# A change to a kernel

A Trainium2 kernel in raw Bass. Each change is traced through the code before it is run; then its result is given, and at the end why.

## The inputs

From the reference program:

~~~python
D_MODEL = 1024
BATCH = 1
SEQ = 512
DEPTH = 2
DEC_BATCH = 1
DEC_SEQ = 32
PAST_LEN = 512
CHUNK = 64
EPS = 1e-6
N_AB = (DEPTH + 1) // 2
N_C = DEPTH // 2
H_A = D_MODEL // 256
DK_A = 128
DV_A = 128
CONV_W = 4
A_QK = H_A * DK_A
A_V = H_A * DV_A
CONV_DIM = 2 * A_QK + A_V
H_B = D_MODEL // 256
HD_B = 128
B_W = H_B * HD_B
FOX_QBLK = 128
HQ_C = D_MODEL // 64
HKV_C = HQ_C // 4
G_C = HQ_C // HKV_C
HD_C = 64
WINDOW = 128
NB_C = WINDOW // CHUNK
H_X = 4
HD_X = 128
MEM_LEN = 256
D_FF = 4 * D_MODEL
AB_IN = CONV_DIM + A_V + 2 * H_A + 3 * B_W + H_B
AB_MIX = A_V + B_W
C_IN = (HQ_C + 2 * HKV_C) * HD_C
C_MIX = HQ_C * HD_C
kernel_name = 'hybrid_stream_gdn_fox_swa_step'
~~~

The reference program's inputs, by name, type and shape:

~~~text
x_prompt: float32 [1, 512, 1024]
mem_prompt: float32 [1, 256, 1024]
x_sample: float32 [1, 32, 1024]
state_gdn: float32 [1, 1, 4, 128, 128]
state_gdn_conv: float32 [1, 1, 3, 1536]
cache_fox_k: float32 [1, 1, 512, 4, 128]
cache_fox_v: float32 [1, 1, 512, 4, 128]
cache_fox_logf: float32 [1, 1, 512, 4]
cache_swa_k: float32 [1, 1, 128, 4, 64]
cache_swa_v: float32 [1, 1, 128, 4, 64]
cache_mem_k: float32 [2, 1, 256, 4, 128]
cache_mem_v: float32 [2, 1, 256, 4, 128]
g_mix: float32 [2, 1024]
w_in_ab: float32 [1, 1024, 3596]
conv_w_a: float32 [1, 4, 1536]
a_log_a: float32 [1, 4]
dt_bias_a: float32 [1, 4]
onorm_g_a: float32 [1, 128]
f_bias_b: float32 [1, 4]
w_out_ab: float32 [1, 1024, 1024]
w_in_c: float32 [1, 1024, 1536]
sinks_c: float32 [1, 16]
w_out_c: float32 [1, 1024, 1024]
g_mem: float32 [2, 1024]
w_xkv: float32 [2, 1024, 1024]
g_cross: float32 [2, 1024]
w_xq: float32 [2, 1024, 512]
w_xo: float32 [2, 512, 1024]
g_mlp: float32 [2, 1024]
w_up: float32 [2, 1024, 4096]
w_down: float32 [2, 4096, 1024]
g_final: float32 [1024]
~~~

## The kernel

This version passes the check below. Parts that the changes do not touch are left out, as marked.

~~~python
import concourse.bass as bass
from concourse import mybir
from contextlib import ExitStack
def build_program(nc, t):
    f32, f32r = mybir.dt.float32, mybir.dt.float32r
    ALU, ACT, AX = mybir.AluOpType, mybir.ActivationFunctionType, mybir.AxisListType
    D = t["x_prompt"].shape[2]
    NPT = t["x_prompt"].shape[1]
    NS = t["x_sample"].shape[1]
    N = NPT + NS
    HALF = N // 2
    KT = D // 128
    H = t["state_gdn"].shape[2]
    HD = 128
# ... lines 15 to 22 left out
    MEM = t["mem_prompt"].shape[1]
    DFF = t["w_up"].shape[2]
    NB = DFF // D
    TT = NPT // 128
# ... lines 27 to 29 left out
    TOK = [(j, 128 * j, 128) for j in range(TT)] + [(TT, NPT, NS)]
    UPAD = PAD + NPT + PAD + NS
    GATES = 3 * H
    LIN = {}
    order = [("in_a", 8, 2), ("in_b", 6, 2)]
# ... lines 35 to 40 left out
    DRAINED = {}
    for name, panels, tpp in order:
        LIN[name] = (p, q, panels, tpp)
        DRAINED[name] = d
        p, q, d = p + panels, q + panels * tpp, d + panels * tpp // (2 if name[:3] == "mlp" else 1)
    PANELS = p
    def last_tile(name):
# ... lines 48 to 53 stand in the diff
    STORES_TOTAL = 2 + 2 * NTOK + 2 + 2 + 4 + 4 + NTOK
    ctx = ExitStack()
    with ctx:
        def sem(name):
            return ctx.enter_context(nc.semaphore(name))
        cursor = [(nc.sbuf_base + 31) // 32 * 32]
        def place(name, shape, dt=f32, at=None):
            size = 4
            for n in shape[1:]:
                size *= n
            size = (size + 31) // 32 * 32
            if at is None:
                at = cursor[0]
                cursor[0] += size
            return nc.alloc_sbuf_tensor_at(name, shape, dt, offset=at)
        x = place("x", [128, KT, N])
        xh_at = cursor[0]
        xh = place("xh", [128, KT, N], f32r)
        xl_at = cursor[0]
        xl = place("xl", [128, KT, N], f32r)
        stage = [place(f"stage{s}", [128, 2048]) for s in range(2)]
        wh = [place(f"wh{s}", [128, 2048], f32r) for s in range(2)]
        wl = [place(f"wl{s}", [128, 2048], f32r) for s in range(2)]
        rstd = place("rstd", [128, N])
        acc_at = cursor[0]
        acc = place("acc", [128, N])
        sq_at = cursor[0]
        sq = place("sq", [128, 2, N])
        probs = place("probs", [128, 3, N], at=acc_at)
        ident = place("ident", [128, 128])
        ones = place("ones", [128, 128])
# ... lines 85 to 98 left out
        eps_col = place("eps_col", [128, 1])
# ... lines 100 to 105 left out
        mem_ss = place("mem_ss", [128, 2])
        mem_rs = place("mem_rs", [128, 2])
        ARENA = cursor[0]
        peak = [ARENA]
        def arena(*parts):
            out, at = [], ARENA
            for part in parts:
                name, shape = part[0], part[1]
                dt = part[2] if len(part) > 2 else f32
                out.append(place(name, shape, dt, at=at))
                size = 4
                for n in shape[1:]:
                    size *= n
                at += (size + 31) // 32 * 32
            peak[0] = max(peak[0], at)
            return out
# ... lines 122 to 129 left out
        size = 4 * KT * GATES
# ... lines 131 to 137 left out
        at = ARENA + 4 * (NCONV * UPAD + H * N)
        at = (at + 31) // 32 * 32
        ka_at = at
# ... lines 141 to 147 left out
        def more(name, shape, dt=f32):
# ... lines 149 to 154 left out
        G = more("G", [128, NTOK, GATES])
# ... lines 156 to 158 left out
        peak[0] = max(peak[0], after_gates[0])
        gat = [ka_at]
        def gbuf(name, shape):
            b = place(name, shape, f32, at=gat[0])
            size = 4
# ... lines 164 to 172 left out
        S = gbuf("S", [128, 3, H, 128])
# ... lines 174 to 189 stand in the diff
        y_rows, yT = arena(("y_rows", [128, NTOK, D]), ("yT", [128, KT, N]))
        assert peak[0] <= nc.sbuf_usable_end, (peak[0], nc.sbuf_usable_end)
        LP = ctx.enter_context(nc.psum_tensor("LP", [128, 4, 512], f32))
        MP = ctx.enter_context(nc.psum_tensor("MP", [128, 4, 512], f32))
        def column(row):
            return cols[:, row:row + 1]
        def gain(norm, k):
            return column(norm * KT + k)
# ... lines 198 to 203 left out
        product_done = sem("product_done")
        drained = sem("drained")
        x_loaded, par_loaded, mask_done = sem("x_loaded"), sem("par_loaded"), sem("mask_done")
        param_turned, param_ready = sem("param_turned"), sem("param_ready")
        x_turned, x_done = sem("x_turned"), sem("x_done")
        sq_ready, sq_used, xh_ready, xs_ready = sem("sq_ready"), sem("sq_used"), sem("xh_ready"), sem("xs_ready")
        stat_done, rstd_ready = sem("stat_done"), sem("rstd_ready")
        act_step, dve_step, pe_step = sem("act_step"), sem("dve_step"), sem("pe_step")
        stored = sem("stored")
        relu_ready, hh_ready, hsq_ready, h_ready, down_mul = (sem("relu_ready"), sem("hh_ready"),
                                                              sem("hsq_ready"), sem("h_ready"), sem("down_mul"))
# ... lines 215 to 218 left out
        tr_ready, pt_ready, o_ready, oh_ready, ol_ready = (sem("tr_ready"), sem("pt_ready"), sem("o_ready"),
                                                           sem("oh_ready"), sem("ol_ready"))
# ... lines 221 to 224 left out
        mem_loaded, mem_act, mem_dve, mem_pe = sem("mem_loaded"), sem("mem_act"), sem("mem_dve"), sem("mem_pe")
# ... lines 226 to 228 left out
        arena_free = sem("arena_free")
        rows_pe, rows_act = sem("rows_pe"), sem("rows_act")
        head_sq, head_sum, head_ln, head_exp, head_mul = (sem("head_sq"), sem("head_sum"), sem("head_ln"),
                                                          sem("head_exp"), sem("head_mul"))
# ... lines 233 to 235 left out
        s_zero, low_done = sem("s_zero"), sem("low_done")
# ... lines 237 to 327 left out
        STORES = [0]
        block = ctx.enter_context(nc.Block())
# ... lines 330 to 342 left out
        def _(sp):
# ... lines 344 to 366 left out
            def first_pair(name, kt=KT):
                src = loads_of(name)
                load(0, src(0), kt, LIN[name][0])
                load(1, src(1), kt, LIN[name][0] + 1)
            def rest(name, kt=KT):
                p0, _, panels, _ = LIN[name]
                src = loads_of(name)
                if panels > 2:
                    with sp.Fori(1, panels // 2) as i:
                        load(0, src(2 * i), kt, p0 + 2 * i)
                        load(1, src(2 * i + 1), kt, p0 + 2 * i + 1)
            def product(name, kt=KT):
                first_pair(name, kt)
                rest(name, kt)
            def mlp(l):
                p0 = LIN[f"mlp{l}"][0]
                up_v = t["w_up"][l].rearrange("(k p) n -> p k n", p=128)
                dn_v = t["w_down"][l].rearrange("(k p) n -> p k n", p=128)
                with sp.Fori(0, NB) as b:
                    for i in range(4):
# ... lines 387 to 402 stand in the diff
                mlp(l)
            first_pair("in_a")
            sp.wait_ge(x_done, KT)
            w = t["w_in_ab"][0].rearrange("(k p) n -> p k n", p=128)
            sp.dma_start(w_gate[:, :, 0:2 * H], w[:, :, 16 * 128:16 * 128 + 2 * H]).then_inc(gate_in, 16)
# ... lines 408 to 411 left out
            p0 = LIN["in_b"][0]
# ... lines 413 to 415 left out
            first_pair("out0")
            sp.wait_ge(product_done, LIN["out0"][1])
# ... lines 418 to 429 stand in the diff
        def _(pool):
            n = [0]
            def step(inst):
                inst.then_inc(mask_done, 1)
                n[0] += 1
                pool.wait_ge(mask_done, n[0])
# ... lines 436 to 465 left out
            for n_, s in enumerate(LEVELS):
                part = level[:, n_, :].rearrange("p (b r c) -> p b r c", r=2, c=s)[:, :, 1, :]
# ... lines 468 to 471 left out
            with pool.Fori(0, PANELS // 2) as i:
                for s in range(2):
                    pool.wait_ge(w_hi, 2 * i + s + 1)
                    pool.tensor_tensor(wl[s][:, :], stage[s][:, :], wh[s][:, :].bitcast(f32), ALU.subtract
# ... lines 476 to 510 stand in the diff
                    with pe.Fori(1, panels // 2) as i:
                        one_pair(name, i, X, None, kt, halves)
            def product(name, X, ready, kt=KT, halves=TOKENS, after_first=None):
                one_pair(name, 0, X, ready, kt, halves, after_first)
                rest(name, X, kt, halves)
            def stat(n):
                def go():
                    pe.wait_ge(sq_used, KT * (n + 1))
                    if n:
                        pe.wait_ge(rstd_ready, n)
                    for half, (a, b) in enumerate(TOKENS):
                        mm = pe.matmul(MP[:, half, 0:HALF], ones[:, :], acc[:, a:b], start=True, stop=True)
                    mm.then_inc(stat_done, 1)
                return go
            XS = (xh, xl)
            def attention(name, also=lambda i: None):
                u0, count = GROUP[name]
                def scores(u):
                    U = UNITS[u]
# ... lines 530 to 581 left out
            for k in range(KT):
                if k >= 2:
                    pe.wait_ge(x_done, k - 1)
                for j, a, P in TOK:
                    mm = pe.transpose(LP[:, 2 * (k % 2) + j // TT, (a % NPT):(a % NPT) + P],
                                      x_rows[0:P, j, 128 * k:128 * k + 128], ident[0:P, 0:P])
# ... lines 588 to 594 stand in the diff
            for k in range(KT):
                for n_, (w, X) in enumerate(((wgh, xh), (wgh, xl), (wgl, xh))):
# ... lines 597 to 650 left out
            pe.wait_ge(drained, last_tile("in_b"))
# ... lines 652 to 745 left out
            def recurrence(name, j):
# ... lines 747 to 772 left out
                else:
                    if j and c == 0:
                        pe.wait_ge(rec_act, j)
                    for h in range(H):
                        o = MP[:, 2, P * h + c * C:P * h + c * C + C]
                        pe.matmul(o, S[:, old, h, :], qe[:, par, h, r], start=True, stop=False, skip_group_check=True)
                        mm = pe.matmul(o, vnew[r, h, :], AT[r, par, h, r], start=False, stop=True,
                                       skip_group_check=True)
                mm.then_inc(rec_pe, 1)
            for j in range(NTOK + 1):
                for what in delta_order(j):
# ... lines 784 to 786 left out
                        recurrence(what[1], j - 1)
# ... lines 788 to 819 stand in the diff
                        mm = pe.transpose(LP[:, h // 2, 256 * (h % 2) + 128 * c:256 * (h % 2) + 128 * c + 128],
# ... lines 821 to 828 stand in the diff
                mlp(l)
            def mlp_block(l, b, after_first):
                P_ = LIN[f"mlp{l}"][0] + 8 * b
                relus, downs = KT * NB * l + KT * b, DRAINED[f"mlp{l}"] + KT * b
                def free(k):
                    if k < 2:
                        return drained, downs - 1 + k
# ... lines 836 to 851 stand in the diff
                mm = pe.transpose(LP[:, 0, 128 * c:128 * c + 128], kc_rows[:, 128 * c:128 * c + 128], ident[:, :])
# ... lines 853 to 876 left out
        def _(act):
            n = [0]
            def step(inst):
                inst.then_inc(act_step, 1)
                n[0] += 1
            def settled():
                act.wait_ge(act_step, n[0])
# ... lines 884 to 886 left out
            def split(s, need):
                act.wait_ge(w_loaded[s], need)
                act.copy(wh[s][:, :], stage[s][:, :]).then_inc(w_hi, 1)
            def splits(p0, t0, tpp, i):
# ... lines 891 to 909 stand in the diff
                dst = rstd[:, :].rearrange("p (a n) -> p a n", a=2)
                step(act.activation(dst, src, ACT.Ln, bias=eps_col[:, :], scale=1.0 / D))
                settled()
                if squared:
                    act.activation(rstd[:, :], rstd[:, :], ACT.Exp, scale=-1.0).then_inc(rstd_ready, 1)
                else:
                    act.activation(rstd[:, :], rstd[:, :], ACT.Exp, scale=-0.5).then_inc(rstd_ready, 1)
            def attention(name, also=lambda i: None):
                u0, count = GROUP[name]
                def exps(u):
                    U = UNITS[u]
# ... lines 921 to 943 left out
                def high(u):
                    U = UNITS[u]
# ... lines 946 to 955 left out
            act.preload_act_table_set("natural_log_exp_and_others")
# ... lines 957 to 963 stand in the diff
            act.wait_ge(gate_in, 16 * 3)
# ... lines 965 to 975 left out
            act.activation(Gb[:, :, 0:H], Gb[:, :, 0:H], ACT.Exp, scale=-1.0).then_inc(gate_act, 1)
# ... lines 977 to 979 left out
# ... lines 980 to 990 stand in the diff
                        act.wait_ge(turn_pe, j + 1)
                        act.copy(row, MP[0:P, j % 4, :]).then_inc(turn_act, 1)
                    for j, a, P in TOK:
                        row = k_out[:, j, :] if j < TT else k_out_s[:, :]
                        act.wait_ge(turn_act, j + 1)
                        dst = t["o_p_fox_k"][0, 0, a:a + P] if j < TT else t["o_s_fox_k"][0, 0]
# ... lines 997 to 1038 left out
                        act.wait_ge(drained, last_tile("in_b"))
# ... lines 1040 to 1116 left out
            store(t["o_p_gdn_state"][0, 0].rearrange("h k v -> k h v"), S[:, 0, :, :])
# ... lines 1118 to 1123 stand in the diff
                if 1 <= h <= H:
                    head_rstd(2 * H + h - 1, 1.0 / HD)
                if h >= 2:
# ... lines 1127 to 1148 stand in the diff
                settled()
                for i, o in ((0, "o_p_mem_k"), (1, "o_p_mem_v")):
                    store(t[o][l, 0].rearrange("(c p) h d -> p c (h d)", p=128), kv_n[:, :, 512 * i:512 * i + 512])
# ... lines 1152 to 1165 stand in the diff
                    for m in range(2):
                        k = 2 * i + m
                        T = t0 + 16 * b + k
                        hcount = KT * NB * l + KT * b + k
                        act.wait_ge(product_done, T + 1)
                        if not (isinstance(hcount, int) and hcount < 2):
                            act.wait_ge(hsq_ready, hcount - 1)
                            act.wait_ge(hh_ready, hcount - 1)
                        act.activation(rel[:, k % 2, :].rearrange("p (a n) -> p a n", a=2),
                                       LP[:, 2 * (k % 2):2 * (k % 2) + 2, 0:HALF], ACT.Relu).then_inc(relu_ready, 1)
                        act.wait_ge(relu_ready, hcount + 1)
# ... lines 1177 to 1197 stand in the diff
            act.copy(kcT[:, :, :].rearrange("p c n -> p (c n)"), LP[:, 0, 0:256]).then_inc(cc_act, 1)
            for j, a, P in TOK:
# ... lines 1200 to 1203 left out
                if j >= TT - 1:
                    act.wait_ge(cc_act, 1 + j + 1)
                    for nm_, src in (("k", kc_out[0:P, j % 2, :]), ("v", v_cn[0:P, j, :])):
                        dst = t[f"o_{'p' if j < TT else 's'}_swa_{nm_}"][0, 0]
# ... lines 1208 to 1214 stand in the diff
                act.copy(y_rows[0:P, j, :].rearrange("p (b n) -> p b n", b=2), LP[0:P, 2 * (j % 2):2 * (j % 2) + 2, :]
# ... lines 1216 to 1220 left out
        def _(dve):
            n = [0]
            def step(inst):
                inst.then_inc(dve_step, 1)
                n[0] += 1
                return n[0]
            def after(count):
# ... lines 1228 to 1262 stand in the diff
                    U = UNITS[u]
# ... lines 1264 to 1274 left out
                        dve.tensor_scalar(nm[0:P, s, :], nm[0:P, s, :], U["scale"], None, ALU.mult
                                          ).then_inc(nm_ready, 1)
# ... lines 1277 to 1341 left out
            for k in range(KT):
                dve.wait_ge(x_turned, k + 1)
                dve.tensor_copy(x[:, k, 0:NPT], LP[:, 2 * (k % 2), 0:NPT])
                dve.tensor_copy(x[:, k, NPT:N], LP[:, 2 * (k % 2) + 1, 0:NS]).then_inc(x_done, 1)
            dve.wait_ge(param_turned, 1)
            dve.wait_ge(param_ready, 1)
            dve.wait_ge(x_turned, KT)
# ... lines 1349 to 1355 stand in the diff
            dve.wait_ge(rstd_ready, 1)
            ta = LIN["in_a"][1]
            def four_conv_rows(i):
                for m in range(4):
                    dve.wait_ge(product_done, ta + 4 * i + m + 1)
# ... lines 1361 to 1512 left out
            for h in range(H + 1):
                if h < H:
                    f = 2 * H + h
                    dve.wait_ge(head_exp, f + 1)
                    dve.scalar_tensor_tensor(out=o_a[:, h, :], in0=o_a[:, h, :], scalar=column(ONORM),
                                             in1=(rstd, acc)[f % 2][:, :], op0=ALU.mult, op1=ALU.mult
                                             ).then_inc(head_mul, 1)
                    dve.wait_ge(head_mul, f + 1)
                    dve.tensor_tensor(o_a[:, h, :], o_a[:, h, :], z[:, h, :], ALU.mult).then_inc(head_y, 1)
                if h:
                    dve.wait_ge(head_hi, h)
# ... lines 1524 to 1556 stand in the diff
                    dve.wait_ge(relu_ready, hcount + 1)
                    if not (isinstance(hcount, int) and hcount < 2):
                        dve.wait_ge(h_ready, hcount - 1)
                    dve.tensor_tensor(hsq[:, k % 2, :], rel[:, k % 2, :], rel[:, k % 2, :], ALU.mult
                                      ).then_inc(hsq_ready, 1)
                    dve.wait_ge(hsq_ready, hcount + 1)
                    dve.wait_ge(hh_ready, hcount + 1)
                    dve.tensor_tensor(hl[:, k, :], hsq[:, k % 2, :], hh[:, k, :].bitcast(f32), ALU.subtract
                                      ).then_inc(h_ready, 1)
                base = NORM_BASE[3 * l + 2]
                for k in range(KT):
                    dve.wait_ge(product_done, t0 + 16 * b + KT + k + 1)
                    count = KT * NB * l + KT * b + k
                    if not (isinstance(count, int) and count < 2):
                        dve.wait_ge(x_done, base + KT + KT * b + k - 1)
                    dve.tensor_tensor(two(dtmp[:, k % 2, :]), banks(k), two(rstd[:, :]), ALU.mult
# ... lines 1573 to 1585 stand in the diff
                dve.wait_ge(product_done, tc + m + 1)
                if m >= 8:
                    dst = (k_c, v_c)[(m - 8) // 2][:, m % 2, :]
                    dve.tensor_tensor(two(dst), banks(m), two(rstd[:, :]), ALU.mult).then_inc(drained, 1)
# ... lines 1590 to 1592 left out
                for h in (2 * m, 2 * m + 1):
                    slot, ho = (h // 8) * 4 + h % 4, (h % 2) * 64
                    inst = dve.scalar_tensor_tensor(
                        out=two(q_c[o:o + 64, slot, :]), in0=LP[ho:ho + 64, 2 * (m % 2):2 * (m % 2) + 2, 0:HALF],
                        scalar=HDC ** -0.5, in1=two(rstd[ho:ho + 64, :]), op0=ALU.mult, op1=ALU.mult)
# ... lines 1598 to 1604 stand in the diff
                                         op0=ALU.mult, op1=ALU.mult).then_inc(y_dve, 1)
# ... lines 1606 to 1617 left out
    _, np_, d = s["x_prompt"]
    ns = s["x_sample"][1]
    _, _, h, dk, dv = s["state_gdn"]
    cw, cdim = s["state_gdn_conv"][2:]
    win, hkv, hdc = s["cache_swa_k"][2:]
    depth, _, mem, hx, hdx = s["cache_mem_k"]
# ... lines 1624 to 1631 left out
    for name, shape in outs:
# ... lines 1633 to 1636 left out
~~~

## The check

Each version is built for the chip and then run in the instruction-level simulator with its race detector on. The run must end, and the outputs must be finite and agree with the reference within bounds. A version can fail by a data race, a semaphore race, a deadlock, NaN or inf, wrong values, a read of memory that it has not written, or a refusal by the build. The simulator fills memory that was never written with NaN and refuses most reads of bytes that still belong to an earlier tile.

## Change 1, to the kernel above

~~~diff
--- before.py
+++ after.py
@@ -48,6 +48,7 @@
         return DRAINED[name] + LIN[name][2] * LIN[name][3]
     PER_LAYER = (2 + NB) * KT
     NORM_BASE = [0, KT, 2 * KT, PER_LAYER, PER_LAYER + KT, PER_LAYER + 2 * KT, 2 * PER_LAYER]
+    LATE_FIRST = [4, 5, 6, 7, 0, 1, 2, 3]
     RES = {"out0": 1, "xo0": 2, "out1": 4, "xo1": 5}
     MASKS = 15 + 6 + 3 + 6 + 6 + 2 + 6 + 2
     GATE_LOGF = 6
@@ -174,16 +175,27 @@
         gsm = gbuf("gsm", [128, 2, 16])
         eg = gbuf("eg", [128, 2, 2, H])
         assert gat[0] <= gates_start
+        mem_at = [ka_at + 4 * H * N]
+        def membuf(name, shape, dt=f32):
+            b = place(name, shape, dt, at=mem_at[0])
+            size = 4
+            for n in shape[1:]:
+                size *= n
+            mem_at[0] += (size + 31) // 32 * 32
+            return b
+        m_rows = membuf("m_rows", [128, 2, D])
+        m_squares = place("m_squares", [128, D], at=mem_at[0])
+        mh, ml = membuf("mh", [128, KT, MEM], f32r), membuf("ml", [128, KT, MEM], f32r)
+        kx_rows, vx_rows = membuf("kx_rows", [128, 2, H * HD]), membuf("vx_rows", [128, 2, H * HD])
+        peak[0] = max(peak[0], mem_at[0])
         (q_c, k_c, v_c, v_cn, kc_out, kc_rows, vc_rows, kcT, PTC) = arena(
             ("q_c", [128, 8, N]), ("k_c", [128, 2, N]), ("v_c", [128, 2, N]),
             ("v_cn", [128, NTOK, HKV * HDC]), ("kc_out", [128, 2, HKV * HDC]),
             ("kc_rows", [128, HKV * HDC]), ("vc_rows", [128, HKV * HDC]), ("kcT", [128, 2, WIN]),
             ("PTC", [128, 2, 5 * 128]))
-        (m_rows, mh, ml, kvT, kv_n, q_x, kx_rows, vx_rows, kxT, PTX) = arena(
-            ("m_rows", [128, 2, D]), ("mh", [128, KT, MEM], f32r), ("ml", [128, KT, MEM], f32r),
+        (kvT, kv_n, q_x, kxT, PTX) = arena(
             ("kvT", [128, KT, MEM]), ("kv_n", [128, 2, D]), ("q_x", [128, H, N]),
-            ("kx_rows", [128, 2, H * HD]), ("vx_rows", [128, 2, H * HD]), ("kxT", [128, H, MEM]),
-            ("PTX", [128, 2, 5 * 128]))
+            ("kxT", [128, H, MEM]), ("PTX", [128, 2, 5 * 128]))
         hh, hl, rel, hsq, dtmp, rstd2 = arena(
             ("hh", [128, KT, N], f32r), ("hl", [128, KT, N], f32r), ("rel", [128, 2, N]),
             ("hsq", [128, 2, N]), ("dtmp", [128, 2, N]), ("rstd2", [128, N]))
@@ -387,16 +399,16 @@
                         load(i % 2, up_v[:, :, bass.ds(b * D + 256 * i, 256)], KT, p0 + 8 * b + i)
                     for i in range(4):
                         load(i % 2, dn_v[:, bass.ds(b * KT, KT), 256 * i:256 * i + 256], KT, p0 + 8 * b + 4 + i)
-            def layer_end(l):
-                rest(f"out{l}")
-                first_pair(f"mem{l}")
-                sp.wait_ge(arena_free, 1 + l)
+            def memory_loads(l):
                 sp.dma_start(m_rows[:, :, :], t["mem_prompt"][0].rearrange("(c p) d -> p c d", p=128)
                              ).then_inc(mem_loaded, 16)
                 sp.dma_start(kx_rows[:, :, :], t["cache_mem_k"][l, 0].rearrange("(c p) h d -> p c (h d)", p=128)
                              ).then_inc(cx_loaded, 16)
                 sp.dma_start(vx_rows[:, :, :], t["cache_mem_v"][l, 0].rearrange("(c p) h d -> p c (h d)", p=128)
                              ).then_inc(cx_loaded, 16)
+            def layer_end(l):
+                rest(f"out{l}")
+                first_pair(f"mem{l}")
                 rest(f"mem{l}")
                 product(f"xq{l}")
                 product(f"xo{l}", 4)
@@ -418,12 +430,15 @@
             for dst, src_, signal in ((kp_rows, "cache_fox_k", kpast_in), (vp_n, "cache_fox_v", vpast_in)):
                 sp.dma_start(dst[:, :, :], t[src_][0, 0].rearrange("(c p) h d -> p c (h d)", p=128)
                              ).then_inc(signal, 16)
+            sp.wait_ge(arena_free, 1)
+            memory_loads(0)
             layer_end(0)
             product("in_c")
             first_pair("out1")
             sp.wait_ge(drained, DRAINED["in_c"] + 4)
             sp.dma_start(kc_rows[:, :], t["cache_swa_k"][0, 0].rearrange("p h d -> p (h d)")).then_inc(cc_loaded, 16)
             sp.dma_start(vc_rows[:, :], t["cache_swa_v"][0, 0].rearrange("p h d -> p (h d)")).then_inc(cc_loaded, 16)
+            memory_loads(1)
             layer_end(1)
             sp.wait_ge(stored, 16 * STORES_TOTAL)
         @block.gpsimd
@@ -476,35 +491,46 @@
                                        ).then_inc(w_lo, 1)
         @block.tensor
         def _(pe):
-            def tile(slot, s, col, W, kt, halves, X, ready=None):
-                w_view = [w[s][:, :].rearrange("p (k n) -> p k n", k=kt) for w in (wh, wl)]
-                mm = None
-                for k in range(kt):
-                    if ready is not None:
-                        pe.wait_ge(ready[0], ready[1] + k + 1)
-                    for n_, (w, part) in enumerate(((0, 0), (0, 1), (1, 0))):
-                        for half, (a, b) in enumerate(halves):
-                            mm = pe.matmul(LP[:, 2 * slot + half, 0:b - a], w_view[w][:, k, col:col + 128],
-                                           X[part][:, k, a:b], start=(k == 0 and n_ == 0),
-                                           stop=(k == kt - 1 and n_ == 2))
-                return mm
             TOKENS = ((0, HALF), (HALF, N))
-            def pair(free, Pn, tpp, kt, halves, X, ready, after_first=None):
+            def block(slot, s, col, k, first, last, kt, halves, X):
+                for n_, (w, part) in enumerate(((wh, 0), (wh, 1), (wl, 0))):
+                    weights = w[s][:, :].rearrange("p (k n) -> p k n", k=kt)[:, k, col:col + 128]
+                    for half, (a, b) in enumerate(halves):
+                        mm = pe.matmul(LP[:, 2 * slot + half, 0:b - a], weights, X[part][:, k, a:b],
+                                       start=(first and n_ == 0), stop=(last and n_ == 2), skip_group_check=True)
+                if last:
+                    mm.then_inc(product_done, 1)
+            def pair(free, Pn, tpp, kt, halves, X, ready, after_first=None, order=None):
+                order, LAG = order or list(range(kt)), 3
+                def wait_free(tt_):
+                    if free(tt_) is not None:
+                        pe.wait_ge(*free(tt_))
                 for s in range(2):
                     pe.wait_ge(w_lo, Pn + s + 1)
-                    for i in range(tpp):
+                    if s == 0 and ready is not None:
+                        wait_free(0)
+                        for i in range(kt + LAG):
+                            if i < kt:
+                                ready(i)
+                                block(0, s, 0, order[i], i == 0, i == kt - 1, kt, halves, X)
+                            if i == kt and after_first is not None:
+                                after_first()
+                            if i == LAG:
+                                wait_free(1)
+                            if i >= LAG:
+                                block(1, s, 128, order[i - LAG], i == LAG, i == kt + LAG - 1, kt, halves, X)
+                    for i in range(2 if s == 0 and ready is not None else 0, tpp):
                         tt_ = s * tpp + i
-                        if free(tt_) is not None:
-                            pe.wait_ge(*free(tt_))
-                        tile(tt_ % 2, s, 128 * i, None, kt, halves, X, ready if tt_ == 0 else None
-                             ).then_inc(product_done, 1)
-                        if tt_ == 0 and after_first is not None:
-                            after_first()
-            def one_pair(name, i, X, ready=None, kt=KT, halves=TOKENS, after_first=None):
+                        wait_free(tt_)
+                        for k in range(kt):
+                            block(tt_ % 2, s, 128 * i, k, k == 0, k == kt - 1, kt, halves, X)
+            def reads(signal, base):
+                return lambda i: pe.wait_ge(signal, base + i + 1)
+            def one_pair(name, i, X, ready=None, kt=KT, halves=TOKENS, after_first=None, order=None):
                 p0, _, _, tpp = LIN[name]
                 d0 = DRAINED[name] + 2 * tpp * i
                 pair(lambda n_: (drained, d0 + n_ - 1) if not isinstance(d0, int) or d0 + n_ >= 2 else None,
-                     p0 + 2 * i, tpp, kt, halves, X, ready, after_first)
+                     p0 + 2 * i, tpp, kt, halves, X, ready, after_first, order)
             def rest(name, X, kt=KT, halves=TOKENS):
                 panels = LIN[name][2]
                 if panels > 2:
@@ -588,7 +614,7 @@
                 mm.then_inc(x_turned, 1)
             pe.wait_ge(x_done, KT)
             pe.wait_ge(param_ready, 2)
-            one_pair("in_a", 0, XS, (xs_ready, 0), after_first=stat(0))
+            one_pair("in_a", 0, XS, reads(xs_ready, 0), after_first=stat(0))
             pe.wait_ge(gate_act, 1)
             pe.wait_ge(gate_dve, 1)
             pe.wait_ge(rstd_ready, 1)
@@ -788,32 +814,41 @@
                     else:
                         inverse(*what, j)
             pe.wait_ge(rec_act, NTOK)
-            for f in range(2 * H, 3 * H):
-                pe.wait_ge(head_sq, f + 1)
-                if f >= 2 * H + 2:
-                    pe.wait_ge(head_mul, f - 1)
-                for half, (a, b) in enumerate(TOKENS):
-                    mm = pe.matmul(MP[:, 2 * (f % 2) + half, 0:HALF], ones[:, :], sq[:, f % 2, a:b],
-                                   start=True, stop=True)
-                mm.then_inc(head_sum, 1)
-            pe.wait_ge(low_done, H)
+            def out0_reads(i):
+                if i == H:
+                    for f in range(2 * H, 3 * H):
+                        pe.wait_ge(head_sq, f + 1)
+                        if f >= 2 * H + 2:
+                            pe.wait_ge(head_mul, f - 1)
+                        for half, (a, b) in enumerate(TOKENS):
+                            mm = pe.matmul(MP[:, 2 * (f % 2) + half, 0:HALF], ones[:, :], sq[:, f % 2, a:b],
+                                           start=True, stop=True)
+                        mm.then_inc(head_sum, 1)
+                if i >= H:
+                    pe.wait_ge(low_done, i - H + 1)
             def layer_end(l):
-                product(f"out{l}", XS, None)
+                if l == 0:
+                    one_pair("out0", 0, XS, out0_reads, order=LATE_FIRST)
+                    pe.wait_ge(head_ln, 3 * H)
+                else:
+                    one_pair("out1", 0, XS)
+                pe.wait_ge(mem_dve, (KT + 1) * l + 1)
                 for k in range(KT):
-                    pe.wait_ge(mem_dve, (KT + 1) * l + 1)
-                    if k >= 2:
-                        pe.wait_ge(mem_dve, (KT + 1) * l + k)
                     for c in range(MEM // 128):
-                        mm = pe.transpose(MP[:, k % 2, 128 * c:128 * c + 128], m_rows[:, c, 128 * k:128 * k + 128],
-                                          ident[:, :])
-                    mm.then_inc(mem_pe, 1)
-                product(f"mem{l}", (mh, ml), (mem_dve, (KT + 1) * l + 1), halves=((0, MEM),))
-                pe.wait_ge(drained, last_tile(f"mem{l}"))
+                        at = MEM * (k // 4) + 128 * c
+                        mm = pe.transpose(MP[:, k % 4, at:at + 128], m_rows[:, c, 128 * k:128 * k + 128], ident[:, :])
+                mm.then_inc(mem_pe, 1)
+                rest(f"out{l}", XS)
+                pe.wait_ge(mem_dve, (KT + 1) * (l + 1))
+                product(f"mem{l}", (mh, ml), None, halves=((0, MEM),))
+                product(f"xq{l}", XS, reads(xs_ready, KT * (3 * l + 1)), after_first=stat(3 * l + 1))
+                pe.wait_ge(rstd_ready, 3 * l + 2)
                 for c in range(MEM // 128):
                     for k in range(KT):
                         mm = pe.transpose(MP[:, 2 * c + k // 4, 128 * (k % 4):128 * (k % 4) + 128],
                                           kvT[:, k, 128 * c:128 * c + 128], ident[:, :])
                 mm.then_inc(cx_pe, 1)
+                pe.wait_ge(drained, last_tile(f"xq{l}"))
                 pe.wait_ge(cx_loaded, 32 * (l + 1))
                 for h in range(H):
                     for c in range(MEM // 128):
@@ -821,8 +856,6 @@
                                           kx_rows[:, c, 128 * h:128 * h + 128], ident[:, :])
                 mm.then_inc(cx_pe, 1)
                 pe.wait_ge(cx_act, 2 * (l + 1))
-                product(f"xq{l}", XS, (xs_ready, KT * (3 * l + 1)), after_first=stat(3 * l + 1))
-                pe.wait_ge(drained, last_tile(f"xq{l}"))
                 attention(f"cross{l}")
                 pe.wait_ge(ol_ready, sum(GROUP[f"cross{l}"]))
                 product(f"xo{l}", XS, None, kt=4)
@@ -836,16 +869,17 @@
                     if k < KT + 2:
                         return relu_ready, relus + k - 1
                     return drained, downs + k - KT - 1
-                pair(free, P_, 2, KT, TOKENS, XS, (xs_ready, KT * (3 * l + 2)) if after_first else None, after_first)
+                pair(free, P_, 2, KT, TOKENS, XS, reads(xs_ready, KT * (3 * l + 2)) if after_first else None,
+                     after_first, LATE_FIRST)
                 pair(lambda n_: free(4 + n_), P_ + 2, 2, KT, TOKENS, XS, None)
-                pair(lambda n_: free(8 + n_), P_ + 4, 2, KT, TOKENS, (hh, hl), (h_ready, relus))
+                pair(lambda n_: free(8 + n_), P_ + 4, 2, KT, TOKENS, (hh, hl), reads(h_ready, relus))
                 pair(lambda n_: free(12 + n_), P_ + 6, 2, KT, TOKENS, (hh, hl), None)
             def mlp(l):
                 mlp_block(l, 0, stat(3 * l + 2))
                 with pe.Fori(1, NB) as b:
                     mlp_block(l, b, None)
             layer_end(0)
-            product("in_c", XS, (xs_ready, KT * 3), after_first=stat(3))
+            product("in_c", XS, reads(xs_ready, KT * 3), after_first=stat(3))
             pe.wait_ge(drained, last_tile("in_c"))
             pe.wait_ge(cc_loaded, 32)
             for c in range(2):
@@ -891,19 +925,23 @@
                 for s in range(2):
                     act.wait_ge(product_done, t0 + 2 * tpp * i + tpp * (s + 1))
                     split(s, 16 * (p0 // 2 + 2) + 16 * i)
+            def split_after(name, T):
+                p0, t0, _, tpp = LIN[name]
+                P_ = p0 + T // tpp
+                act.wait_ge(product_done, t0 + T + 1)
+                split(P_ % 2, 16 * (P_ // 2 + 2))
             def product(name):
                 p0, t0, panels, tpp = LIN[name]
                 with act.Fori(0, panels // 2) as i:
                     splits(p0, t0, tpp, i)
-            def norm(n_, last=False):
-                g = n_
-                for k in range(KT):
-                    act.wait_ge(x_done, NORM_BASE[n_] + k + 1)
-                    if k >= 2:
-                        act.wait_ge(sq_used, KT * n_ + k - 1)
-                    act.activation(sq[:, k % 2, :], x[:, k, :], ACT.Square).then_inc(sq_ready, 1)
-                    if not last:
-                        act.activation(xh[:, k, :], x[:, k, :], ACT.Copy, scale=gain(g, k)).then_inc(xh_ready, 1)
+            def square(n_, k):
+                act.wait_ge(x_done, NORM_BASE[n_] + k + 1)
+                if k >= 2:
+                    act.wait_ge(sq_used, KT * n_ + k - 1)
+                act.activation(sq[:, k % 2, :], x[:, k, :], ACT.Square).then_inc(sq_ready, 1)
+            def high_part(n_, k):
+                act.wait_ge(x_done, NORM_BASE[n_] + k + 1)
+                act.activation(xh[:, k, :], x[:, k, :], ACT.Copy, scale=gain(n_, k)).then_inc(xh_ready, 1)
             def make_rstd(n_, squared=False):
                 act.wait_ge(stat_done, n_ + 1)
                 src = MP[:, 0:2, 0:HALF]
@@ -957,7 +995,9 @@
             act.wait_ge(param_turned, 1)
             act.copy(cols[:, :], MP[:, 0, 0:NROW]).then_inc(param_ready, 1)
             act.wait_ge(param_ready, 1)
-            norm(0)
+            for k in range(KT):
+                square(0, k)
+                high_part(0, k)
             split(0, 16)
             split(1, 16)
             make_rstd(0)
@@ -980,11 +1020,9 @@
             act.wait_ge(conv_dve, 2)
             act.preload_act_table_set("silu_and_others")
             act.activation(z[:, :, :], z[:, :, :], ACT.Silu).then_inc(conv_act, 2)
-            p0, t0, _, _ = LIN["in_b"]
             for T in range(NCONV):
                 if T % 2:
-                    act.wait_ge(product_done, t0 + T + 1)
-                    split(T // 2 % 2, 16 * ((p0 + T // 2) // 2 + 2))
+                    split_after("in_b", T)
                 if T == 7:
                     for j, a, P in TOK:
                         row = k_out[:, j, :] if j < TT else k_out_s[:, :]
@@ -1118,6 +1156,7 @@
             store(t["o_s_gdn_state"][0, 0].rearrange("h k v -> k h v"), S[:, 1, :, :])
             act.wait_ge(rec_act, NTOK)
             act.wait_ge(stored, 16 * STORES[0])
+            act.nop().then_inc(arena_free, 1)
             for h in range(H + 2):
                 if h < H:
                     head_square(2 * H + h, o_a[:, h, :])
@@ -1127,22 +1166,32 @@
                     act.wait_ge(head_y, h - 1)
                     act.copy(xh[:, h - 2, :], o_a[:, h - 2, :]).then_inc(head_hi, 1)
             def layer_end(l):
-                product(f"out{l}")
-                act.wait_ge(stored, 16 * STORES[0])
-                act.nop().then_inc(arena_free, 1)
-                act.wait_ge(mem_loaded, 16 * (l + 1))
-                for c in range(MEM // 128):
-                    step(act.activation(kv_n[:, c, :], m_rows[:, c, :], ACT.Square, accum_out=mem_ss[:, c:c + 1]))
-                settled()
-                step(act.activation(mem_rs[:, :], mem_ss[:, :], ACT.Ln, bias=eps_col[:, :], scale=1.0 / D))
-                settled()
-                act.activation(mem_rs[:, :], mem_rs[:, :], ACT.Exp, scale=-0.5).then_inc(mem_act, 1)
-                for k in range(KT):
-                    act.wait_ge(mem_pe, KT * l + k + 1)
-                    act.activation(mh[:, k, :], MP[:, k % 2, 0:MEM], ACT.Copy, scale=gain(7 + l, k)
-                                   ).then_inc(mem_act, 1)
-                norm(3 * l + 1)
-                product(f"mem{l}")
+                for T in range(KT):
+                    if T % 2:
+                        split_after(f"out{l}", T)
+                    square(3 * l + 1, T)
+                    if T == 1:
+                        act.wait_ge(mem_loaded, 16 * (l + 1))
+                        for c in range(MEM // 128):
+                            step(act.activation(m_squares[:, :], m_rows[:, c, :], ACT.Square,
+                                                accum_out=mem_ss[:, c:c + 1]))
+                            settled()
+                        step(act.activation(mem_rs[:, :], mem_ss[:, :], ACT.Ln, bias=eps_col[:, :], scale=1.0 / D))
+                        settled()
+                        act.activation(mem_rs[:, :], mem_rs[:, :], ACT.Exp, scale=-0.5).then_inc(mem_act, 1)
+                    for k in range(2 * (T - 4), 2 * (T - 3)) if T >= 4 else ():
+                        act.wait_ge(mem_pe, l + 1)
+                        if k >= 4:
+                            act.wait_ge(mem_dve, (KT + 1) * l + k - 2)
+                        at = MEM * (k // 4)
+                        act.activation(mh[:, k, :], MP[:, k % 4, at:at + MEM], ACT.Copy, scale=gain(7 + l, k)
+                                       ).then_inc(mem_act, 1)
+                for T in range(KT):
+                    if T % 2:
+                        split_after(f"mem{l}", T)
+                    high_part(3 * l + 1, T)
+                make_rstd(3 * l + 1)
+                product(f"xq{l}")
                 act.wait_ge(cx_pe, 2 * l + 1)
                 for c in range(MEM // 128):
                     step(act.copy(kv_n[:, c, :].rearrange("p (b n) -> p b n", b=2), MP[:, 2 * c:2 * c + 2, :]))
@@ -1152,14 +1201,17 @@
                 act.nop().then_inc(cx_act, 1)
                 act.wait_ge(cx_pe, 2 * l + 2)
                 act.copy(kxT[:, :, :].rearrange("p (b h) n -> p b (h n)", b=2), LP[:, 0:2, :]).then_inc(cx_act, 1)
-                rstd_then_product(3 * l + 1, f"xq{l}")
                 attention(f"cross{l}")
-                product(f"xo{l}")
-                norm(3 * l + 2)
+                for T in range(KT):
+                    if T == 3:
+                        split_after(f"xo{l}", T)
+                    square(3 * l + 2, T)
+                    if T >= KT - 4:
+                        high_part(3 * l + 2, T)
+                for k in range(4):
+                    high_part(3 * l + 2, k)
+                split_after(f"xo{l}", KT - 1)
                 mlp(l)
-            def rstd_then_product(n_, name):
-                make_rstd(n_)
-                product(name)
             def mlp_block(l, b, last):
                 p0, t0, _, _ = LIN[f"mlp{l}"]
                 for i in range(4):
@@ -1177,21 +1229,30 @@
                         act.activation(hh[:, k, :], rel[:, k % 2, :], ACT.Square).then_inc(hh_ready, 1)
                     split(i % 2, 16 * ((p0 + i) // 2 + 2) + 64 * b)
                 for i in range(4):
+                    if last:
+                        square(3 * l + 3, 2 * i)
+                        next_input(l, 2 * i)
+                    if last and i == 3:
+                        square(3 * l + 3, 2 * i + 1)
+                        next_input(l, 2 * i + 1)
                     act.wait_ge(product_done, t0 + 16 * b + 8 + 2 * (i + 1))
-                    if not (last and i >= 2):
+                    if not (last and l == 1 and i >= 2):
                         split(i % 2, 16 * ((p0 + 4 + i) // 2 + 2) + 64 * b)
+                    if last and i < 3:
+                        square(3 * l + 3, 2 * i + 1)
+                        next_input(l, 2 * i + 1)
+            def next_input(l, k):
+                if l == 0:
+                    high_part(3, k)
             def mlp(l):
                 act.wait_ge(stored, 16 * STORES[0])
                 p0, t0, _, _ = LIN[f"mlp{l}"]
                 make_rstd(3 * l + 2, squared=True)
                 mlp_block(l, 0, False)
-                end = NB if l == 0 else NB - 1
-                with act.Fori(1, end) as b:
+                with act.Fori(1, NB - 1) as b:
                     mlp_block(l, b, False)
-                if l == 1:
-                    mlp_block(l, NB - 1, True)
+                mlp_block(l, NB - 1, True)
             layer_end(0)
-            norm(3)
             make_rstd(3)
             product("in_c")
             act.wait_ge(cc_pe, 1)
@@ -1208,7 +1269,6 @@
                         store(dst.rearrange("p h d -> p (h d)"), src)
             attention("swa")
             layer_end(1)
-            norm(6, last=True)
             make_rstd(6)
             for j, a, P in TOK:
                 act.wait_ge(y_pe, j + 1)
@@ -1228,35 +1288,29 @@
                 dve.wait_ge(dve_step, count)
             def settled():
                 after(n[0])
-            def norm(n_, last=False):
-                g = n_
-                for k in range(KT):
-                    if not last:
-                        dve.wait_ge(xh_ready, KT * n_ + k + 1)
-                        dve.wait_ge(x_done, NORM_BASE[n_] + k + 1)
-                        dve.scalar_tensor_tensor(out=xl[:, k, :], in0=x[:, k, :], scalar=gain(g, k),
-                                                 in1=xh[:, k, :].bitcast(f32), op0=ALU.mult, op1=ALU.subtract
-                                                 ).then_inc(xs_ready, 1)
-                    dve.wait_ge(sq_ready, KT * n_ + k + 1)
-                    if k:
-                        dve.wait_ge(sq_used, KT * n_ + k)
-                        dve.tensor_tensor(acc[:, :], acc[:, :], sq[:, k % 2, :], ALU.add).then_inc(sq_used, 1)
-                    else:
-                        dve.tensor_copy(acc[:, :], sq[:, 0, :]).then_inc(sq_used, 1)
+            def accumulate(n_, k):
+                dve.wait_ge(sq_ready, KT * n_ + k + 1)
+                if k:
+                    dve.wait_ge(sq_used, KT * n_ + k)
+                    dve.tensor_tensor(acc[:, :], acc[:, :], sq[:, k % 2, :], ALU.add).then_inc(sq_used, 1)
+                else:
+                    dve.tensor_copy(acc[:, :], sq[:, 0, :]).then_inc(sq_used, 1)
+            def low_part(n_, i, k):
+                dve.wait_ge(xh_ready, KT * n_ + i + 1)
+                dve.scalar_tensor_tensor(out=xl[:, k, :], in0=x[:, k, :], scalar=gain(n_, k),
+                                         in1=xh[:, k, :].bitcast(f32), op0=ALU.mult, op1=ALU.subtract
+                                         ).then_inc(xs_ready, 1)
             def banks(T):
                 s = T % 2
                 return LP[:, 2 * s:2 * s + 2, 0:HALF]
             def two(v):
                 return v.rearrange("p (a n) -> p a n", a=2)
-            def residual_product(name):
-                _, t0, panels, tpp = LIN[name]
-                with dve.Fori(0, KT // 4) as i:
-                    for m in range(4):
-                        dve.wait_ge(product_done, t0 + 4 * i + m + 1)
-                        dst = x[:, bass.ds(4 * i + m, 1), :].rearrange("p o (a n) -> p (o a) n", a=2)
-                        dve.tensor_tensor(dst, banks(m), dst, ALU.add).then_inc(x_done, 1)
-                        dve.wait_ge(x_done, NORM_BASE[RES[name]] + 4 * i + m + 1)
-                        dve.nop().then_inc(drained, 1)
+            def residual_tile(name, k):
+                t0 = LIN[name][1]
+                dve.wait_ge(product_done, t0 + k + 1)
+                dve.tensor_tensor(two(x[:, k, :]), banks(k), two(x[:, k, :]), ALU.add).then_inc(x_done, 1)
+                dve.wait_ge(x_done, NORM_BASE[RES[name]] + k + 1)
+                dve.nop().then_inc(drained, 1)
             def attention(name, also=lambda i: None):
                 u0, count = GROUP[name]
                 def scored(u):
@@ -1349,7 +1403,9 @@
             step(dve.memset(ua[:, :, 0:PAD], 0.0))
             dve.tensor_copy(ua[:, :, PAD + NPT:PAD + NPT + PAD].rearrange("p f i -> p i f"),
                             MP[:, 1, 0:PAD * NCONV].rearrange("p (i f) -> p i f", i=PAD)).then_inc(param_ready, 1)
-            norm(0)
+            for k in range(KT):
+                low_part(0, k, k)
+                accumulate(0, k)
             dve.wait_ge(gate_act, 1)
             dve.tensor_tensor(wgl[:, :, :], w_gate[:, :, :], wgh[:, :, :].bitcast(f32), ALU.subtract
                               ).then_inc(gate_dve, 1)
@@ -1524,33 +1580,46 @@
                     dve.tensor_tensor(xl[:, h - 1, :], o_a[:, h - 1, :], xh[:, h - 1, :].bitcast(f32), ALU.subtract
                                       ).then_inc(low_done, 1)
             def layer_end(l):
-                residual_product(f"out{l}")
-                dve.wait_ge(mem_act, (KT + 1) * l + 1)
-                for c in range(MEM // 128):
-                    inst = dve.tensor_scalar(m_rows[:, c, :], m_rows[:, c, :], mem_rs[:, c:c + 1], None, ALU.mult)
-                inst.then_inc(mem_dve, 1)
-                for k in range(KT):
-                    dve.wait_ge(mem_act, (KT + 1) * l + k + 2)
-                    dve.scalar_tensor_tensor(out=ml[:, k, :], in0=MP[:, k % 2, 0:MEM], scalar=gain(7 + l, k),
-                                             in1=mh[:, k, :].bitcast(f32), op0=ALU.mult, op1=ALU.subtract
-                                             ).then_inc(mem_dve, 1)
-                norm(3 * l + 1)
-                _, t0, panels, tpp = LIN[f"mem{l}"]
-                with dve.Fori(0, KT // 4) as i:
-                    for m in range(4):
-                        dve.wait_ge(product_done, t0 + 4 * i + m + 1)
-                        dve.tensor_copy(kvT[:, bass.ds(4 * i + m, 1), :].rearrange("p o n -> p (o n)"),
-                                        LP[:, 2 * (m % 2), 0:MEM]).then_inc(drained, 1)
+                for T in range(KT):
+                    residual_tile(f"out{l}", T)
+                    if T:
+                        accumulate(3 * l + 1, T - 1)
+                    if T == 2:
+                        dve.wait_ge(mem_act, (KT + 1) * l + 1)
+                        for c in range(MEM // 128):
+                            inst = dve.tensor_scalar(m_rows[:, c, :], m_rows[:, c, :], mem_rs[:, c:c + 1], None,
+                                                     ALU.mult)
+                        inst.then_inc(mem_dve, 1)
+                    for k in range(2 * (T - 4), 2 * (T - 3)) if T >= 4 else ():
+                        dve.wait_ge(mem_act, (KT + 1) * l + k + 2)
+                        at = MEM * (k // 4)
+                        dve.scalar_tensor_tensor(out=ml[:, k, :], in0=MP[:, k % 4, at:at + MEM],
+                                                 scalar=gain(7 + l, k), in1=mh[:, k, :].bitcast(f32),
+                                                 op0=ALU.mult, op1=ALU.subtract).then_inc(mem_dve, 1)
+                accumulate(3 * l + 1, KT - 1)
+                t0 = LIN[f"mem{l}"][1]
+                for T in range(KT):
+                    dve.wait_ge(product_done, t0 + T + 1)
+                    dve.tensor_copy(kvT[:, T, :], LP[:, 2 * (T % 2), 0:MEM]).then_inc(drained, 1)
+                    low_part(3 * l + 1, T, T)
                 dve.wait_ge(rstd_ready, 3 * l + 2)
                 t0 = LIN[f"xq{l}"][1]
                 for m in range(H):
                     dve.wait_ge(product_done, t0 + m + 1)
                     dve.tensor_tensor(two(q_x[:, m, :]), banks(m), two(rstd[:, :]), ALU.mult).then_inc(drained, 1)
                 attention(f"cross{l}")
-                residual_product(f"xo{l}")
-                norm(3 * l + 2)
+                for T in range(KT):
+                    residual_tile(f"xo{l}", T)
+                    if T:
+                        accumulate(3 * l + 2, T - 1)
+                    if T > KT - 4:
+                        low_part(3 * l + 2, T - 5, T - 1)
+                low_part(3 * l + 2, 3, KT - 1)
+                accumulate(3 * l + 2, KT - 1)
+                for k in range(4):
+                    low_part(3 * l + 2, 4 + k, k)
                 mlp(l)
-            def mlp_block(l, b):
+            def mlp_block(l, b, last=False):
                 t0, d0 = LIN[f"mlp{l}"][1], DRAINED[f"mlp{l}"]
                 for k in range(KT):
                     hcount = KT * NB * l + KT * b + k
@@ -1573,13 +1642,21 @@
                                       ).then_inc(drained, 1)
                     dve.wait_ge(drained, d0 + KT * b + k + 1)
                     dve.tensor_tensor(x[:, k, :], x[:, k, :], dtmp[:, k % 2, :], ALU.add).then_inc(x_done, 1)
+                    if last and k:
+                        next_norm(l, k - 1)
+                if last:
+                    next_norm(l, KT - 1)
+            def next_norm(l, k):
+                if l == 0:
+                    low_part(3, k, k)
+                accumulate(3 * l + 3, k)
             def mlp(l):
                 dve.wait_ge(rstd_ready, 3 * l + 3)
                 mlp_block(l, 0)
-                with dve.Fori(1, NB) as b:
+                with dve.Fori(1, NB - 1) as b:
                     mlp_block(l, b)
+                mlp_block(l, NB - 1, True)
             layer_end(0)
-            norm(3)
             dve.wait_ge(rstd_ready, 4)
             tc = LIN["in_c"][1]
             for m in range(12):
@@ -1598,7 +1675,6 @@
                 inst.then_inc(drained, 1)
             attention("swa")
             layer_end(1)
-            norm(6, last=True)
             dve.wait_ge(rstd_ready, 7)
             for k in range(KT):
                 dve.scalar_tensor_tensor(out=yT[:, k, :], in0=x[:, k, :], scalar=gain(6, k), in1=rstd[:, :],
~~~

### Trace

1. The diff in order.
 - `LATE_FIRST` is a new constant.
 - `membuf` puts m_rows, mh, ml, kx_rows, vx_rows at `ka_at + 4*H*N`, with m_squares over mh. The cross arena shrinks to kvT, kv_n, q_x, kxT, PTX.
 - SP: `memory_loads` leaves `layer_end`. The `arena_free` wait stays for layer 0 only.
 - PE: `block`/`pair` interleave tiles 0 and 1 with LAG 3. out0 reads k=4..7 first. The memory transposes use four MP banks, and xq moves ahead of the kvT transposes.
 - ACT/DVE: `norm` is split into square, high_part, accumulate and low_part, woven into out, mem, xo and the last MLP block. The `stored` wait leaves `layer_end`, and the `arena_free` increment is now made once.

2. `pair`, kt=8, ready given. Tile 0 uses LP banks 0-1 and runs at i=0..7. Tile 1 uses banks 2-3 and runs at i=3..10, after `wait_free(1)` at i=3. `product_done` rises at i=7 and i=10, in tile order. Does interleaving break accumulation? The two groups are in different banks, and the Trainium skill's PSUM page limits what a first matmul clears to its own bank. Closed.

3. Weights: `split_after("out0", 1)` waits `t0+2`, both tiles of panel p0, then needs load `P_//2+2` of that slot. T=3, 5, 7 continue likewise. For xo, kt=4 gives tpp 4, so T=3 and T=7 are right. The late split at T=7 feeds only MLP panel 1, while tiles 0 and 1 use panel 0. No cycle.

4. out(l) run by hand. ACT at T=1 waits `mem_loaded` and raises `mem_act` to 9l+1. DVE at T=2 scales m_rows and raises `mem_dve`. PE has finished tiles 0..3 by then and transposes into banks k%4 at offsets 0 and 1 KiB. Two offsets of 1 KiB fill a 2 KiB bank exactly. ACT at T=6 with k=4 waits `mem_dve` 9l+2, which is ml 0 done, so bank 0 is free of DVE. DVE k waits `mem_act` 9l+k+2, after ACT's read of that bank. No bank collision and no deadlock: the needed ml 0 comes at DVE T=4. m_squares is written with `settled()` each time before mh covers it.

5. Does high_part overwrite xh while out still reads it? It follows `square(...,7)`, which waited for the eighth `x_done`, itself behind the last `product_done`. Closed. In xo only k=0..3 of XS are read, and ACT writes k=4..7 early; k=0..3 follow the eighth `x_done`. DVE at T=5 calls `low_part(n, 0, 4)`, matching the first xh_ready. PE then takes LATE_FIRST in the same order.

6. kvT transposes lost their wait for the mem drains. xq tile 1 waits `drained >= DRAINED["xq"]`, which is all earlier drains. `rstd_ready` 3l+2 clears ACT's read of MP 0-1. Closed.

7. Last MLP block: square 0 waits the first final x_done; i=1 needs x_done 3 from panel 1, already split; i=3 needs panel 3, split at i=1. `sq_used` 6 for square 7 comes from DVE's `next_norm` of 5 at k=6. This moves. For l=1, skipping the splits at i=2, 3 matches the end of the panels.

8. Layout, bytes from ARENA, N=544, H=4, KT=8. The printed sum with NCONV 12 and UPAD 550 puts ka_at at 35104, so m_rows starts at 43808. The swa arena: q_c 0-17408, k_c to 21760, v_c to 26112, v_cn to 31232, kc_out to 33280, kc_rows to 34304, vc_rows to 35328, kcT to 36352, PTC to 41472. So `memory_loads(1)` misses every swa buffer. It does cover dtmp (43520-47872) and rstd2, but SP first waits `DRAINED["in_c"] + 4`, after the MLP finished. Closed.

9. The cross arena now: kvT 0-8192, kv_n to 16384, q_x to 25088, kxT to 29184, PTX 29184-34304. Which swa bytes does it reuse? kc_out wholly, and v_cn slots 3 and 4 (29184-30208 and 30208-31232), all under PTX. Those are the sources of the swa stores: `if j >= TT - 1:` issues `store` from `kc_out[0:P, j % 2, :]` and `v_cn[0:P, j, :]` for j=3, 4.

10. What orders those DMA reads before cross1 writes PTX? Formerly `layer_end` ran `act.wait_ge(stored, 16 * STORES[0])` and then released `arena_free` 1+l. For layer 1 both are gone. After the stores, ACT goes straight to `attention("swa")` and `layer_end(1)`. That function is printed whole and has no wait on `stored` before `attention("cross1")`; the next is in `mlp(1)`. PE, DVE and SP show none on that path either. mem_loaded, cx_loaded and the compute semaphores say nothing of these stores.

11. Could the queue close it? The DMA page says completion is not FIFO per issuing engine, and that only the completion semaphore orders a DMA against a later access. Later ACT instructions do not wait for a store issued on its queue. The attention bodies are partly left out; the printed parts show no wait on `stored`.

12. Layer 0 by comparison: the new `arena_free` increment sits behind `rec_act` NTOK and all stores, and the kv_n stores are covered by the wait in `mlp(0)`. The same protection is missing only between the swa stores and layer 1's cross buffers. The exact owners of the gate buffers under m_rows are in left-out lines.

13. Weighing: the interleaving, counts and banks close. The open place is PTX at 29184-34304 being written in cross1 while the stores of v_cn slots 3, 4 and kc_out have no ordered end. In time the stores probably finish long before, so values would be right, but nothing orders the two, which the race detector should report. The forecast is a data race.

Verdict before the run: it fails with a data race (chance of passing: 24 in 100).

### Result

The version failed with a data race.

~~~text
RaceCondition: Single-core race (core 0)
WRITE(PTX_149) without proper synchronization with prior op READ(v_cn_139) that updates stored to 320, but this WRITE only waited on stored >= 288. The prior op is SDMA packets on HWDGE queue of Activation (qActDynamicHW) engines 0,1,2,3,4,5,6,7,8,9,10,11,12,13,14,15 (#20 on engine 0).
Prior Instruction I-11128 : ACT DMACopy out=[dt.float32@o_p_swa_v_set:[[256, 128], [1, 256]]] in=[dt.float32@v_cn_139_set+768:[[1280, 128], [1, 256]]] queue=qActDynamicHW mode=Copy oob_is_err=True cce_op=AluOpType.bypass single_packet=False ant_dge_precooked=True  update:S[stored]+=16
Current Instruction I-11627 : ACT TensorCopy wait:S[o_ready]>=69 out=[dt.float32@PTX_149_set:[[1280, 128], [1, 512]]] in=[dt.float32@MP_set:[[2048, 128], [1, 512]]]  update:S[pt_ready]++1
~~~

## Trying a fix

Steps 9 and 10 found this. The read, `stored` to 320, is the swa store of `v_cn` element 768, slot 3; the `PTX` write is ACT's in cross1, and its 288 is 16 * 18 from `mlp(0)`. The wait dropped from `layer_end` has to return before the cross buffers are written, without the old `arena_free` release.

~~~diff
--- before.py
+++ after.py
@@ -1193,4 +1193,5 @@
                 make_rstd(3 * l + 1)
                 product(f"xq{l}")
+                act.wait_ge(stored, 16 * STORES[0])
                 act.wait_ge(cx_pe, 2 * l + 1)
                 for c in range(MEM // 128):
~~~

In layer 1 ACT now waits for 16 * 22 = 352 before `kv_n`, `kxT` and `PTX`. PE enters cross1 only after `cx_act`, so work behind it is ordered too. Layer 0 repeats a wait already met. The four swa stores are issued earlier and depend on nothing later, so no deadlock is added. `kvT` and `q_x` miss `kc_out` and `v_cn` slots 3 and 4. The early loads keep their place. The remaining risk is a second fault in the tail of layer 1, not yet reached. Chance of passing: 88 in 100.

The patched version passed the check.

The run confirms that the new wait removes the reported race and that no second fault appears in the simulator's check; the patched version was not run on a chip. It cures the fault and keeps the early loads and interleaving. It gives up the overlap of the `swa` stores with the `kv_n` and `kxT` copies, whose bytes miss those stores' sources. The text of the try says that the wait has to return before the cross buffers are written; of these buffers only `PTX` covers the sources, so the reported race needs it only before the first write of `PTX`.

## Why change 1 failed

The deciding rule is in the Trainium skill's DMA page: completion is not FIFO per issuing engine, and only the full semaphore count shows that a transfer is over. Before the change, `act.wait_ge(stored, 16 * STORES[0])` in `layer_end` stood ahead of cross1 and protected the sources. The change deletes it, and nothing else orders the four `swa` stores before ACT writes `PTX` over `v_cn` slots 3 and 4 and `kc_out`. A chip could store overwritten values in `o_p_swa_v` if the store were still reading. No run shows that happening.

The trace in hindsight. The forecast of a data race was right. Steps 9 and 10 decided it; step 10 holds, and step 9 holds for the bytes that the stores read. As a list of all reused swa bytes step 9 is too short: the cross arena also covers `q_c`, `k_c`, `v_c`, `v_cn` slots 0 to 2 and `kc_rows`, which the swa stores do not read. Recounted: 29184, 34304, 31232, 43808 and 43520-47872 all agree. Step 8 takes NCONV and PAD from left-out lines, and step 11 leaves the attention bodies partly unseen; the message settles the latter, since only 288 had been waited for. The guess in step 13 that the stores end early was not tested. The trace named no second fault, and the patched version shows none in the check.

To carry over. When an edit deletes or moves a wait on a store semaphore, or changes the layout of memory that stores read, recompute which buffers overlap the sources of stores that may still be in flight. Then check that a wait for the full completion count, on the writing engine or on one that it is ordered after, comes before the first write over them.
